# A change to a kernel

A Trainium2 kernel in raw Bass. Each change is traced through the code before it is run; then its result is given, and at the end why.

## The inputs

From the reference program:

~~~python
D_MODEL = 1024
BATCH = 1
SEQ = 256
DEPTH = 1
ATT_Q_HEADS = 8
ATT_KV_HEADS = 2
ATT_HEAD_DIM = 64
WINDOW = 128
ATT_BLOCK = 128
GLA_HEADS = 4
GLA_DK = 64
GLA_DV = 128
GLA_GATE_RANK = 16
GLA_GATE_NORMALIZER = 16.0
GLA_CHUNK = 64
N_EXPERTS = 32
TOP_K = 4
D_EXPERT = 1024
SWIGLU_LIMIT = 7.0
SWIGLU_ALPHA = 1.702
MOE_BLOCK = 128
NORM_EPS = 1e-6
ATT_WIDTH = ATT_Q_HEADS * ATT_HEAD_DIM
ATT_KV_WIDTH = ATT_KV_HEADS * ATT_HEAD_DIM
GLA_K_WIDTH = GLA_HEADS * GLA_DK
GLA_V_WIDTH = GLA_HEADS * GLA_DV
MIX_WIDTH = ATT_WIDTH + GLA_V_WIDTH
IN_SPLITS = (ATT_WIDTH, ATT_KV_WIDTH, ATT_KV_WIDTH, GLA_K_WIDTH, GLA_K_WIDTH, GLA_V_WIDTH, GLA_V_WIDTH, GLA_GATE_RANK)
IN_WIDTH = 2 * ATT_WIDTH + 2 * ATT_KV_WIDTH + 2 * GLA_K_WIDTH + 2 * GLA_V_WIDTH + GLA_GATE_RANK - ATT_WIDTH
HEAD_DIM = 64
NSA_HEADS = 4
NSA_W = NSA_HEADS * HEAD_DIM
NSA_CMP_LEN = 32
NSA_CMP_STRIDE = 16
NSA_CMP_HIDDEN = 256
NSA_SEL_BLOCK = 64
NSA_TOPN = 16
NSA_WINDOW = 512
MOBA_HEADS = 4
BIG = 1e9
def setup_inputs(seed=0):
    out = dict(first_inputs(seed))
    for name, value in second_inputs(seed + 1).items():
        if name != "x":
            out[name + "_2"] = value
    for name, value in third_inputs(seed + 2).items():
        if name != "x":
            out[name + "_3"] = value
    return out
def setup_inputs(seed=0):
    import zlib
    import numpy as np
    out = dict(_drawn_inputs(seed))
    spreads = {}
    factors = {'g_post_mix': 2.821,
     'g_post_ffn': 5.619,
     'sinks': 3.042,
     'b_mlp1': 4.62,
     'b_mlp2': 5.574,
     'c_3': 8.0,
     'w_ada_3': 8.0,
     'b_ada_3': 8.0,
     'norm1_3': 8.0,
     'norm2_3': 8.0,
     'w_in_3': 8.0,
     'w_ret_o_3': 8.0,
     'q_norm_3': 8.0,
     'kv_norm_3': 8.0,
     'w_uq_3': 8.0,
     'w_ukv_3': 8.0,
     'w_mla_o_3': 8.0,
     'w_out_3': 8.0,
     'w_grp_3': 8.0,
     'b_grp_3': 64.0,
     'w_exp_3': 8.0,
     'b_exp_3': 64.0,
     'w1_3': 8.0,
     'w3_3': 8.0,
     'w2_3': 8.0,
     'final_norm_3': 7.933}
    for name, (base, spread) in spreads.items():
        noise = np.random.default_rng([zlib.crc32(name.encode()), seed]).standard_normal(out[name].shape)
        drawn = base * np.exp(spread * noise) if base else spread * noise
        out[name] = __import__('jax').numpy.asarray(drawn.astype(out[name].dtype))
    for name, factor in factors.items():
        out[name] = (out[name] * factor).astype(out[name].dtype)
    return out
~~~

## The kernel

This version passes the check below. Parts that the changes do not touch are left out, as marked.

~~~python
from contextlib import ExitStack
import numpy as np
import concourse.bass as bass
from concourse import mybir
F32 = mybir.dt.float32
ALU = mybir.AluOpType
ACT = mybir.ActivationFunctionType
AX = mybir.AxisListType
P = 128
S = 256
NT = S // P
D = 1024
KT = D // P
# ... lines 14 to 22 left out
SLAB = 4096
BANK = 512
# ... lines 25 to 39 left out
COUNT3 = END1
THROUGH3 = COUNT3 + 1
QUAD_OF = THROUGH3 + QUADS
WORK_COLUMNS = QUAD_OF + PASSES3 + 2
NIOTA = 96
# ... lines 45 to 53 stand in the diff
    ("u1T", [], 4), ("in3", [2] * 10, 0), ("gates3", [2] * 4, 0),
    ("retT", [], 4), ("reto", [2, 2], 0), ("cqT", [], 3), ("uq", [4, 4], 0), ("ukv", [8], 0),
    ("mlaT", [], 4), ("mlao", [3, 1], 0), ("mergeT", [], 4), ("out3", [3, 1], 0),
    ("u2T", [], 4), ("route3", [], 1), ("rank3", [], 1),
]
def product_plan():
    first, end, first_slab, release, product, slab = {}, {}, {}, [], 0, 0
# ... lines 61 to 67 left out
        end[name] = product
    return first, end, first_slab, release
def constants():
# ... lines 71 to 76 left out
    large = 16 + (np.log(nf / np.float32(16)) / np.float32(np.log(8.0)) * 16).astype(np.int32)
# ... lines 78 to 83 left out
    b = np.arange(P // PART)[None, :, None]
    i = np.arange(PART)[None, None, :]
    diag = ((s // PART == b) & (i >= s % PART)).reshape(P, P)
    same = np.concatenate([np.arange(P)[:, None] // (2 * m) == np.arange(P // (2 * m))[None, :] for m in NARROW], 1)
# ... lines 88 to 98 left out
    c = {
        "c_ident": np.eye(P), "c_flip": np.eye(P)[::-1], "c_window": window, "c_causal": causal, "c_onehot": onehot, "c_diag": diag, "c_same": same,
# ... lines 101 to 107 left out
GVSLOTS = 3
# ... lines 109 to 117 left out
def build(nc, I, out, rel_scratch):
    first, end, first_slab, release = product_plan()
    landed = landed_plan()
    with ExitStack() as ctx:
# ... lines 122 to 125 left out
        ring = sb("ring", [P, SLOTS, SLAB])
        X = sb("X", [P, NT, D])
        H = sb("H", [P, NT, D])
        HTY = sb("HTY", [P, SLAB])
        HT = HTY[:, 0:KT * S].rearrange("p (k s) -> p k s", k=KT)
        Y = HTY[:, KT * S:].rearrange("p (a d) -> p a d", a=NT)
        MOD = sb("MOD", [P, 6, D])
        spare = sb("spare", [P, GVSLOTS * D + 12 * S])
        GV = spare[:, 0:GVSLOTS * D].rearrange("p (v d) -> p v d", v=GVSLOTS)
        BD = spare[:, GVSLOTS * D:GVSLOTS * D + 8 * S].rearrange("p (g h s) -> p g h s", g=4, h=2)
        QL = spare[:, GVSLOTS * D + 8 * S:].rearrange("p (l c i) -> p l c i", l=len(WIDE), c=2)
# ... lines 137 to 141 left out
        ident = sb("ident", [P, P])
        window = sb("window", [P, S])
        causal = sb("causal", [P, S])
        diag, same = sb("diag", [P, P]), sb("same", [P, sum(P // (2 * m) for m in NARROW)])
        heads2 = sb("heads2", [P, 2])
        ones = sb("ones", [P, S])
        tri = sb("tri", [P, P])
        work = ctx.enter_context(nc.sbuf_tensor("work", [P, WORK_COLUMNS], mybir.dt.int32))
# ... lines 150 to 157 left out
        def shaped(v, shape):
            names = "abcd"[:len(shape)]
            if len(shape) == 1:
                return v
            return v.rearrange(f"p ({' '.join(names)}) -> p {' '.join(names)}",
                               **{k: s for k, s in zip(names, shape)})
        def carve(base, *shape):
            n = int(np.prod(shape))
            assert base + n <= 13312, (base, shape)
            return shaped(scr[:, base:base + n], shape)
        def borrow(base, *shape):
            n = int(np.prod(shape))
            assert D <= base and base + n <= GVSLOTS * D + 12 * S, (base, shape)
            return shaped(spare[:, base:base + n], shape)
# ... lines 172 to 176 left out
        cvec = shaped(cols[:, 0:16], (2, KT))
# ... lines 178 to 180 left out
        cmp_pe = shaped(cols[:, 32:64], (2, 16))
        csil = shaped(cols[:, 64:80], (2, KT))
# ... lines 183 to 186 left out
        att_stat = [{n: stat[:, 144 + 32 * b + 4 * i:148 + 32 * b + 4 * i]
                     for i, n in enumerate(("max", "shift", "sum", "inv", "sink"))} for b in range(2)]
# ... lines 189 to 191 left out
        product_ready, product_free = sem("product_ready"), sem("product_free")
# ... lines 193 to 195 left out
        zeros_ready, zeros_again = sem("zeros_ready"), sem("zeros_again")
# ... lines 197 to 230 left out
        lin = {n: sem("lin_" + n) for n in ("spans", "span_exp", "spans_weighed", "parts", "part_exp", "parts_weighed", "merged")}
        sS, sP, sPT = carve(6400, 4, S), carve(7424, 4, S), carve(8448, 2, 4, P)
        BIASR, BIASCR, flip = carve(6400, 8, S), carve(8448, NT, 4, NCMP), carve(8704, P)
        ada_bias = [scr[0:6 * D // P, col:col + P] for col in (6144, 5120)]
        ada_quarters = carve(6272, P), carve(5248, P)
        ada_halves = carve(6272, P), carve(6016, P)
        places = [ring[:, i, :] for i in range(SLOTS)] + [scr[:, 9216:9216 + SLAB], MOD[:, 2:6, :].rearrange("p m d -> p (m d)")]
        Q1, AV = carve(0, 4, S), carve(1024, NT, P)
        GQ, GK = carve(1280, 2, S), carve(1792, 2, S)
        GVV, GG = carve(2304, NT, BANK), carve(3328, NT, BANK)
        GA, GZ, GL, CUM = carve(4352, S), carve(4608, 2, S), carve(5120, 2, S), carve(5632, 2, S)
        XG, XS, GPT = carve(0, KT, C1), carve(256, S), carve(512, S)
        aT = carve(768, 2, P)
        m1_arrivals = [carve(1024 + SLAB * j, 2, 2 * F1) for j in range(2)]
# ... lines 245 to 254 left out
        gatesT = spare[0:E1, 4160:4416]
        b2row = spare[0:E1, 4416:5440]
        m1_slabs = [shaped(ring[:, j, :], (2, 2 * F1)) for j in range(3)] + [
            MOD[:, 1:5, :].rearrange("p (k m) d -> p k (m d)", k=2), shaped(HTY[:, :], (4, D)), carve(9216, 4, D)]
        flat_h = H.rearrange("p a d -> p (a d)")
        KL, KN = shaped(flat_h[:, 0:D], (len(WIDE), 2, P)), shaped(flat_h[:, D:2 * D], (len(NARROW), 2, S))
# ... lines 261 to 267 stand in the diff
        GN = carve(1792, NT, 12)
        KCT, BLOCKS, CHID = carve(1824, 2, S), carve(2336, 2, 16, NCMP), carve(2816, 2, 2, NCMP)
        VC = carve(2880, 64)
        CMID = carve(12032, 2, P)
        cmp_b1 = [scr[32 * (kv + 1):32 * (kv + 1) + 1, 13056:13312] for kv in range(2)]
        cw2, pww = carve(12288, 2, 2, 64), carve(12544, 2, S)
        convrow = scr[0:CONVW, 13056:13312]
        convw = carve(2944, 2, 32)
        CA, CG, CACC = carve(3520, 2, CONVW - 1 + S), carve(4096, 2, S), carve(4608, 2, S)
        CTOK, CSIL = carve(3520, NT, S), carve(4608, 2, S)
        QH, FH, IH, GH = carve(9472, 2, S), carve(9984, 2, S), carve(10496, NT, S), carve(11008, NT, S)
        HCUM, HLOG = carve(11520, 2, S), carve(4096, 2, S)
        ONSA = carve(12032, 4, 64)
        FFT = carve(0, 32, S)
        RQ, RK = carve(0, 8, S), carve(2048, 8, S)
        RV, RG = carve(4096, NT, D), carve(6144, NT, D)
        RTMP = carve(8192, 2, 4, S)
        RT = carve(8192, 4, 2, S)
        CQ, CKV, KPE = carve(10240, NT, 384), carve(11008, NT, S), carve(11520, 2, S)
        CQT, CKVT = carve(12032, 3, S), carve(12800, 2, S)
        MG1, MG2 = carve(0, NT, D), MOD[:, 0:2, :]
        QNT, QPE, KNT, VV = carve(0, 8, S), carve(2048, 2, 4, S), carve(4096, 8, S), carve(9472, NT, D)
        YM = carve(0, NT, D)
        def borrow3(base, *shape):
            return borrow(GVSLOTS * D + base, *shape)
# ... lines 293 to 308 left out
        XG3, YS3 = shaped(flat_bias[:, 0:D], (KT, SLOTS3)), flat_bias[:, D:2 * D]
        m3_slabs = [scr[:, 0:SLAB], scr[:, SLAB:2 * SLAB], scr[:, 9216:9216 + SLAB]] + [ring[:, i, :] for i in range(SLOTS)]
        m3_slabs = [shaped(v, (2, 2, 4, F3)) for v in m3_slabs[0:4]] + [shaped(v, (JOBS, D)) for v in m3_slabs[4:]]
        m3_arrivals = [shaped(v, (2, 2, 4, F3)) for v in (MOD[:, 1:5, :].rearrange("p m d -> p (m d)"), HTY)]
# ... lines 313 to 325 left out
        def bias_of(u, pair):
# ... lines 327 to 334 left out
            return m[:, k0:S].unsqueeze(1).to_broadcast([P, 2, nk])
# ... lines 336 to 351 left out
        def span_keys(i):
            m = LEVELS[i]
            if m in WIDE:
                return KL[:, i].rearrange("p c (b j) -> p c b j", j=m)
            return halves(KN[:, i - len(WIDE)], m)[0]
        def span_queries(n, i):
            m = LEVELS[i]
            v = QL[:, i] if m in WIDE else lin_tiles[n]["QN"][:, i - len(WIDE)]
# ... lines 360 to 363 left out
        def slot(s, k, n, off=0):
            return shaped(places[place(s)][:, off:off + k * n], (k, n))
# ... lines 366 to 368 left out
        def _(sp):
# ... lines 370 to 425 left out
            sp.wait_ge(product_ready, end["out1"])
# ... lines 427 to 432 left out
            sp.wait_ge(product_ready, end["route1"])
# ... lines 434 to 475 left out
            def expert_slab(q, j, dst=None, landed=None):
                dst = m3_slabs[j] if dst is None else dst
                landed = m3_landed[j] if landed is None else landed
                if j < 4:
                    k0, first_expert = 2 * BANK // 2 * (j // 2), JOBS * q + 2 * (j % 2)
                    for x, w in enumerate((w1, w3e)):
# ... lines 482 to 518 left out
        def _(pool):
# ... lines 520 to 523 left out
            def row(ap):
                return ap.partition_broadcast(P)
            def vector(v):
# ... lines 527 to 530 left out
                pool.dma_start(GV[:, v % GVSLOTS, :], row(src)).then_inc(vec_landed[v % GVSLOTS], 16)
            with nc.allow_non_contiguous_dma("short vectors"):
# ... lines 533 to 536 left out
                for i, (area, value) in enumerate(((tab[32:33, :], 1.0), (ones[:, :], 1.0), (BD[:, :, :, :], 0.0),
                                                   (KC[:, :, :], 0.0))):
                    pool.memset(area, value).then_inc(zeros_ready, 1)
                    pool.wait_ge(zeros_ready, i + 1)
# ... lines 541 to 545 left out
                const(diag[:, :], I["c_diag"])
                const(same[:, :], I["c_same"])
                const(heads2[:, :], I["c_heads2"])
                const(tri[:, :], I["c_tri"])
# ... lines 550 to 557 left out
                const(b_router, row(I["b_router"][0]))
                const(b_route3[:, 0:G3], row(I["b_grp_3"][0]))
                const(b_route3[:, G3:], row(I["b_exp_3"][0]))
                const(qn_row, row(I["q_norm_3"][0]))
                const(kvn_row, row(I["kv_norm_3"][0]))
                const(gla_norm, row(I["g_gla_norm"][0]))
                const(sinks, row(I["sinks"][0]))
                const(conv_g, row(I["conv_ln_g_2"][0]))
                const(conv_b, row(I["conv_ln_b_2"][0]))
                const(hgrn_g, row(I["hgrn_norm_g_2"][0]))
            assert n[0] == n_rel + n_consts
            pool.wait_ge(product_free, end["h1T"])
            pool.memset(KN, 0.0).then_inc(zeros_ready, 1)
            pool.wait_ge(rel_stored, 16)
            rs = rel_scratch
            pool.dma_start(BIASR, bass.AP(rs.tensor, 0, [[1, P], [BANK, 8], [1, S]])).then_inc(rel_landed, 16)
            with nc.allow_non_contiguous_dma("every sixteenth distance"):
                for t in range(NT):
                    for h in range(4):
# ... lines 577 to 582 stand in the diff
                pool.wait_ge(early_landed[j], 16 + 16)
                pool.sem_inc(moved[j], 1)
            pool.wait_ge(m1["counted"], 1)
            with pool.Fori(1, E1) as e:
                through = pool.value_load(work[0:1, bass.ds(e + (THROUGH - 1), 1)], min_val=1, max_val=PASSES)
# ... lines 588 to 620 left out
        def _(pe):
            done = [0]
            def bank():
                if done[0] >= PBANKS:
                    pe.wait_ge(product_free, done[0] - PBANKS + 1)
                return ps[:, done[0] % PBANKS, :]
            def close(mm):
                mm.then_inc(product_ready, 1)
                done[0] += 1
# ... lines 630 to 635 left out
            def turn(src, ready=None):
                for a in range(NT):
                    if ready is not None:
                        pe.wait_ge(ready, a + 1)
                    for half in range(2):
                        b = bank()
                        for k in range(4):
                            mm = pe.transpose(b[:, P * k:P * (k + 1)], src[:, a, P * (4 * half + k):P * (4 * half + k + 1)],
                                              ident[:, :])
                        close(mm)
            def tokens(rhs, width, lhs=HT, nk=KT, tiles=range(NT)):
                if width * NT <= BANK:
                    b = bank()
                    for a in range(NT):
                        mm = mm_k(b[:, a * width:(a + 1) * width], lambda k: lhs[:, k, P * a:P * (a + 1)], rhs, nk)
                    close(mm)
                else:
                    for a in tiles:
                        b = bank()
                        close(mm_k(b[:, 0:width], lambda k: lhs[:, k, P * a:P * (a + 1)], rhs, nk))
            def features(cols_of, rhs=HT, nk=KT, m=P):
                b = bank()
                for i, c in enumerate(cols_of):
# ... lines 659 to 665 left out
                close(mm)
# ... lines 667 to 685 left out
            def modulation(name, j, i):
                mod_parts(first_slab[name] + i - (4 if name == "ada1b" else 0), j, i)
                mod_spread(done[0], ada_quarters[j])
            def mod_parts(s, j, i):
                weights(s)
                w = slot(s, KT, BANK)
                b = bank()
# ... lines 693 to 697 left out
                for t in range(4):
                    mm = pe.matmul(b[32 * t:32 * (t + 1), 0:P], ident[0:n, 4 * i + t:4 * i + t + 1].to_broadcast([n, 32]), ada_bias[j],
                                   start=False, stop=True)
                close(mm)
            def mod_spread(parts, quarters):
                pe.wait_ge(product_free, parts)
                b = bank()
                for t in range(4):
                    mm = pe.matmul(b[:, P * t:P * (t + 1)], ident[:, 32 * t:32 * t + 1].to_broadcast([P, P]), quarters,
                                   start=True, stop=True)
                close(mm)
# ... lines 709 to 733 left out
            def attend(u):
# ... lines 735 to 738 left out
                for kt in range(-(-nk // P)):
                    n = min(P, nk - P * kt)
                    for h in range(4):
                        mm = pe.transpose(ps[0:n, 6 + kt, P * h:P * (h + 1)], sP[:, h, P * kt:P * kt + n], ident[:, :])
# ... lines 743 to 753 left out
            def attention(u0, u1, between=lambda i: None):
                scores(u0)
                for u in range(u0, u1):
                    if u + 1 < u1:
                        scores(u + 1)
# ... lines 759 to 765 stand in the diff
                        for i in range(PART):
                            mm = pe.matmul(b[:, 0:8 * PART].rearrange("p (t h i) -> p t h i", t=NT, h=4)[:, tile, 2 * pair:2 * pair + 2, i],
                                           LD[:, pair, i, P * tile:P * (tile + 1)], heads2[:, :], start=True, stop=True)
                close(mm)
                pe.wait_ge(lin["spans_weighed"], n + 1)
                heads = [slice(64 * h, 64 * h + 64) for h in range(2)]
                for h in range(2):
                    b = bank()
                    for j in range(len(NARROW)):
                        for tile in range(NT):
                            for pair in range(2):
                                c = (P // 2) * ((NT * j + tile) * 2 + pair)
                                mm = pe.matmul(b[:, c:c + P // 2], KN[heads[h], j, pair, P * tile:P * (tile + 1)],
                                               lin_tiles[n]["QN"][heads[h], j, pair, P // 2 * tile:P // 2 * (tile + 1)], start=True, stop=True)
                    close(mm)
                for h in range(2):
                    b = bank()
                    r = slice(64 * h, 64 * h + 1)
                    pe.matmul(b[:, :].rearrange("p (c n) -> p c n", c=2), BD[r, 0, 1 - h, 0:P], ones[r, :].unsqueeze(1).to_broadcast([1, 2, S]),
                              start=True, stop=False, skip_group_check=True)
                    for i in range(1, len(WIDE)):
                        m = WIDE[i]
                        for block in range(S // (2 * m)):
                            tile, row = divmod(2 * m * block, P)
                            for pair in range(2):
                                c = P * (2 * tile + pair) + row + m
                                mm = pe.matmul(b[row:row + m, c:c + m], KL[heads[h], i, pair, m * block:m * (block + 1)],
                                               QL[heads[h], i, pair, m * block:m * (block + 1)], start=False, stop=True, skip_group_check=True)
                    close(mm)
                for h in range(2):
                    b = bank()
                    for pair in range(2):
                        mm = pe.matmul(b[:, P * pair:P * (pair + 1)], KL[heads[h], 0, pair, :], QL[heads[h], 0, pair, :], start=True, stop=True)
                    close(mm)
            def linear_outputs(n, v, dv):
                for a in range(NT):
                    pe.wait_ge(lin["merged"], NT * n + a + 1)
                    b = bank()
                    for h in range(4):
                        for kt in range(a + 1):
                            w = AT[0][:, h, P * a:P * (a + 1)] if kt == 0 else AT[1][:, h, :]
                            mm = pe.matmul(b[:, h * dv:(h + 1) * dv], w, v[:, kt, h * dv:(h + 1) * dv], start=kt == 0, stop=kt == a)
                    close(mm)
            pe.wait_ge(first_landed, 16 * n_first)
            pe.wait_ge(cond_ready, 1)
            parts = [0] * 4
            for x in range(5):
                if x < 4:
                    mod_parts(first_slab["ada1a"] + x, 0, first_gains[x])
                    parts[x] = done[0]
                if x >= 1:
                    mod_spread(parts[x - 1], ada_halves[(x - 1) % 2])
            pe.wait_ge(rel_consts_landed, 16 * n_rel)
            pe.wait_ge(zeros_ready, 4)
            b = bank()
            close(pe.matmul(b[0:8, :], tab, onehot, start=True, stop=True))
# ... lines 822 to 845 left out
            b = bank()
# ... lines 847 to 849 left out
                mm = pe.matmul(b[:, S * c:S * (c + 1)], wgu[:, P * c:P * (c + 1)], GA[0:16, :], start=True, stop=True)
            close(mm)
            pe.wait_ge(rel_landed, 16 * (1 + 4 * NT))
            for i in range(4):
                b = bank()
# ... lines 855 to 865 stand in the diff
            turn(Y)
            pe.wait_ge(product_free, end["mix1T"])
            wide_by_tile("out1")
            turn(H, h2_ready)
            pe.wait_ge(product_free, end["h2T"])
            tokens(lambda k: wr1[:, k, :], E1)
            pe.wait_ge(m1["masked"], 1)
            b = bank()
            for a in range(NT):
                pe.matmul(b[:, E1 * a:E1 * (a + 1)], tri[:, :], MASK[:, a, :], start=True, stop=a == 0)
# ... lines 876 to 879 left out
            close(mm)
            def sum_bank(a, half):
                return ps[:, 4 + 2 * a + half, :]
            def start_sums():
                pe.wait_ge(gates_ready, 1)
                for a in range(NT):
                    mm = pe.transpose(ps[0:E1, 7, P * a:P * (a + 1)], GT[:, a, :], ident[:, :])
# ... lines 887 to 902 left out
            def turn_tokens(n):
                pe.wait_ge(m1["slots_read"], n + 1)
                for i in range(2):
                    mm = pe.transpose(ps[:, 3, P * i:P * (i + 1)], XS[:, i:S:2], ident[:, :])
                mm.then_inc(m1["turn_tokens"], 1)
            def back(n):
                pe.wait_ge(m1["pick_back"], n + 1)
                for a in range(NT):
                    mm = pe.transpose(ps[:, 2, S + P * a:S + P * (a + 1)], PICKG[:, a, :, :].rearrange("p t c -> p (t c)"),
                                      ident[:, :])
# ... lines 913 to 932 left out
            def turn_hidden(n):
                pe.wait_ge(m1["hidden"], n + 1)
                pe.wait_ge(m1["back_read"], n + 1)
                for i in range(2):
                    mm = pe.transpose(ps[:, 2, P * i:P * (i + 1)], aS[:, i:S:2], ident[:, :])
# ... lines 938 to 951 left out
            def scatter(n, last=False):
                pe.wait_ge(m1["down_read"], n + 1)
                for a in range(NT):
                    for half in range(2):
                        r = slice(2 * C1 * half, 2 * C1 * (half + 1))
# ... lines 957 to 975 left out
            pe.wait_ge(product_free, end["rank1"])
# ... lines 977 to 1219 left out
            def back(n):
                pe.wait_ge(m3["pick_back"], n + 1)
                pe.wait_ge(m3["turn_read"], n + 1)
                for a in range(NT):
                    mm = pe.transpose(ps[:, 1, S + P * a:S + P * (a + 1)], PICKG3[:, a, :], ident[:, :])
# ... lines 1225 to 1251 left out
        def _(act):
# ... lines 1253 to 1255 left out
            def step(ins):
                ins.then_inc(act_step, 1)
                steps[0] += 1
                act.wait_ge(act_step, steps[0])
            def product():
                g = done[0]
                act.wait_ge(product_ready, g + 1)
                done[0] += 1
                return ps[:, g % PBANKS, :]
            def read(dst, src, func=ACT.Copy, **kw):
                act.activation(dst, src, func, **kw).then_inc(product_free, 1)
            def two(b, n=S):
                return b[:, 0:2 * n].rearrange("p (c n) -> p c n", c=2)
# ... lines 1269 to 1296 left out
            def attention(u0, u1, between=lambda i: None):
                for u in range(u0, u1):
# ... lines 1299 to 1303 left out
                    if kind == "window":
                        act.activation(st["sink"], st["sink"], ACT.Exp)
                    for h in range(4):
                        ins = act.activation(sP[:, h, 0:nk], sS[:, h, 0:nk], ACT.Exp, bias=st["shift"][:, h:h + 1],
# ... lines 1308 to 1315 left out
                    act.activation(sPT[0:n, 0:kts, :, :].rearrange("p k h q -> p k (h q)"), ps[0:n, 6:6 + kts, :], ACT.Copy)\
                        .then_inc(att["turned_copied"], 1)
            def decays(n):
                act.wait_ge(lin["spans"], n + 1)
                act.activation(KL, KL, ACT.Exp)
                for i in range(len(WIDE), len(LEVELS)):
# ... lines 1322 to 1328 stand in the diff
                for h in range(2):
                    read(NP[:, :, h:4:2, :], product().rearrange("p (l c n) -> p l c n", l=len(NARROW) * NT, c=2))
                for h in range(2):
                    b = product()
                    act.activation(AT[0][:, h:4:2, 0:P], two(b[:, 0:S], P), ACT.Copy)
                    read(AT[1][:, h:4:2, :], two(b[:, S:2 * S], P))
                for h in range(2):
                    read(AT[0][:, h:4:2, P:S], two(product(), P))
# ... lines 1337 to 1339 left out
            def log_sigmoid_part(dst, src):
                step(act.activation(dst, src, ACT.Abs))
                step(act.activation(dst, dst, ACT.Exp, scale=-1.0))
# ... lines 1343 to 1363 left out
            read(GQ[:, :, :], two(product()), scale=0.125)
            read(GK[:, :, :], two(product()))
# ... lines 1366 to 1371 left out
            b = product()
            act.activation(GZ[:, 0, :], b[:, 0:S], ACT.Identity, bias=b_gate[:, 0:1])
            read(GZ[:, 1, :], b[:, S:2 * S], ACT.Identity, bias=b_gate[:, 1:2])
            act.wait_ge(product_free, end["gate1"])
            log_sigmoid_part(GL[:, :, :], GZ[:, :, :])
# ... lines 1377 to 1389 stand in the diff
            turned()
            wide_by_tile(H, 2)
            turned()
            read(LOGITS1[:, :, 4:], two(product(), E1))
            act.wait_ge(route_shift, 1)
            act.activation(LX[:, :, :], LX[:, :, :], ACT.Exp).then_inc(route_exp, 1)
# ... lines 1396 to 1408 left out
            def gate(n):
                act.wait_ge(m1["glu"], n + 1)
                act.activation(sig, glu, ACT.Sigmoid, scale=1.702).then_inc(m1["sig"], 1)
# ... lines 1412 to 1466 left out
            act.activation(FH[:, :, :], FH[:, :, :], ACT.Sigmoid, scale=-1.0).then_inc(keep_ready, 1)
# ... lines 1468 to 1476 left out
            def between_units(i):
                modulation(1, i)
                if i == 2:
                    decays(1)
                if i == 5:
                    linear_products(1)
# ... lines 1483 to 1546 left out
            act.activation(LE[:, :, :], LE[:, :, :], ACT.Exp).then_inc(route_exp, 1)
# ... lines 1548 to 1575 left out
            for a in range(NT):
                act.wait_ge(m3["sum"], a + 1)
                step(act.activation(Y[:, a, :].rearrange("p (c n) -> p c n", c=2), ps[:, 4 + 2 * a:6 + 2 * a, :], ACT.Square,
                                    scale=1.0 / 32.0, accum_out=var[:, a:a + 1]))
                act.activation(std[:, a:a + 1], var[:, a:a + 1], ACT.Sqrt, bias=small_eps).then_inc(out_root, 1)
        @block.vector
        def _(dve):
# ... lines 1583 to 1585 left out
            def step(ins):
                ins.then_inc(dve_step, 1)
                steps[0] += 1
                dve.wait_ge(dve_step, steps[0])
            def tell(ins, signal, value):
                ins.then_inc(signal, 1)
                dve.wait_ge(signal, value)
# ... lines 1593 to 1599 left out
            def moments(src, i):
                n = src.shape[-1]
                parts = -(-n // BANK)
                for c in range(parts):
                    step(dve.bn_stats(bnst[:, 6 * c:6 * c + 6], src[:, BANK * c:min(n, BANK * (c + 1))]))
                step(dve.bn_aggr(moment[:, 2 * i:2 * i + 2], bnst[:, 0:6 * parts]))
# ... lines 1606 to 1615 left out
            def both(v):
                return v.unsqueeze(1).to_broadcast([P, NT, v.shape[-1]])
            def gain_scale(scale):
                m = MOD[:, scale, :]
# ... lines 1620 to 1622 left out
            def rms_modulate_tile(src, shift, scale, ready, a):
                moments(src[:, a, :], a)
                inverse_roots(1, 1e-6, square=True, first=a)
                step(dve.scalar_tensor_tensor(H[:, a, :], src[:, a, :], rstd[:, a:a + 1], MOD[:, scale, :], ALU.mult, ALU.mult))
# ... lines 1627 to 1643 left out
            def center_scale(dst, src, i):
                step(dve.tensor_scalar(dst, src, moment[:, 2 * i:2 * i + 1], rstd[:, i:i + 1], ALU.subtract, ALU.mult))
            def add_layer_norm(src, ready, after=lambda a: None):
                for a in range(NT):
# ... lines 1648 to 1652 left out
                    ins = dve.scalar_tensor_tensor(X[:, a, :], X[:, a, :], moment[:, 2 * a:2 * a + 1], gain, ALU.subtract, ALU.mult)
# ... lines 1654 to 1658 left out
            def shift(u):
# ... lines 1660 to 1672 left out
                if kind == "window":
                    sink = sinks[:, 4 * grp:4 * grp + 4]
                    step(dve.tensor_tensor(st["max"], st["max"], sink, ALU.max))
                    step(dve.tensor_tensor(st["sink"], sink, st["max"], ALU.subtract))
                tell(dve.tensor_scalar(st["shift"], st["max"], FLOOR, -1.0, ALU.max, ALU.mult), att["shift"], u + 1)
            def finish(u):
# ... lines 1679 to 1694 left out
                tell(dve.tensor_tensor(ONSA if add else dst, o, st["inv"].unsqueeze(2).to_broadcast([P, 4, width]), ALU.mult),
# ... lines 1696 to 1698 left out
            def attention(u0, u1, between=lambda i: None):
                shift(u0)
                for u in range(u0, u1):
                    if u + 1 < u1:
                        shift(u + 1)
# ... lines 1704 to 1721 stand in the diff
                return x[:, pair, :].unsqueeze(1).to_broadcast([P, PART, S])
            ld4 = [LD[:, pair].rearrange("p i (g s) -> p i g s", s=PART) for pair in range(2)]
            def parts(n, cum):
# ... lines 1725 to 1737 stand in the diff
                for tile in range(NT):
                    a = AT[tile][:, :, 0:P]
                    shape = [P, 4, P // PART, PART]
                    t = tmp.rearrange("p (h g j) -> p h g j", h=4, j=PART)
                    step(dve.tensor_tensor(t, lin_tiles[n]["diag"][:, tile].unsqueeze(2).to_broadcast(shape),
                                           diag.rearrange("p (g j) -> p g j", j=PART).unsqueeze(1).to_broadcast(shape), ALU.mult))
                    ag = a.rearrange("p h (g j) -> p h g j", j=PART)
                    step(dve.tensor_tensor(ag, ag, t, ALU.add))
                    first_block = 0
                    for i, m in enumerate(NARROW):
                        blocks = P // (2 * m)
                        t = tmp[:, 0:2 * P].rearrange("p (h b j) -> p h b j", h=4, j=m)
                        step(dve.tensor_tensor(t, NP[:, NT * i + tile].rearrange("p h (b j) -> p h b j", j=m),
                                               same[:, first_block:first_block + blocks].unsqueeze(1).unsqueeze(3).to_broadcast([P, 4, blocks, m]),
                                               ALU.mult))
                        ar = a.rearrange("p h (b t j) -> p h b t j", t=2, j=m)[:, :, :, 1, :]
                        ins = dve.tensor_tensor(ar, ar, t, ALU.add)
                        step(ins) if m > PART else tell(ins, lin["merged"], NT * n + tile + 1)
                        first_block += blocks
            def head_norm(n, o, gate, width, ready):
                squares = lin_tiles[n]["squares"]
                step(dve.tensor_tensor(squares, o, o, ALU.mult))
                step(dve.tensor_reduce(var[:, 0:8], squares.rearrange("p a (h d) -> p (a h) d", h=4), AX.X, ALU.add))
# ... lines 1761 to 1765 left out
                step(dve.tensor_tensor(oh, oh, rstd[:, 0:8].rearrange("p (a h) -> p a h", a=NT).unsqueeze(3).to_broadcast([P, NT, 4, width]),
                                       ALU.mult))
                tell(dve.tensor_tensor(o, o, gate, ALU.mult), mix_ready, ready)
            def log_sigmoid_sums(n, z, part, cum, factor):
                dve.wait_ge(loglog_ready, n)
                for c in range(2):
                    ins = dve.scalar_tensor_tensor(part[:, c, :], z[:, c, :], 0.0, part[:, c, :], ALU.min, ALU.subtract)
# ... lines 1773 to 1785 left out
            for a in range(NT):
                step(dve.scalar_tensor_tensor(H[:, a, :], X[:, a, :], rstd[:, a:a + 1], MOD[:, 1, :], ALU.mult, ALU.mult))
            dve.wait_ge(product_free, end["ada1a"])
            for a in range(NT):
                tell(dve.tensor_tensor(H[:, a, :], H[:, a, :], MOD[:, 0, :], ALU.add), h1_ready, a + 1)
# ... lines 1791 to 1808 stand in the diff
            gain_gate(2)
            gain_scale(4)
            for a in range(NT):
                dve.wait_ge(product_free, end["out1"] - 2 * (NT - 1 - a))
                add_gated_norm_tile(H, 2, a)
                rms_modulate_tile(X, 3, 4, h2_ready, a)
            step(dve.memset(LOGITS1[:, :, 0:4], 1.0e30))
            dve.wait_ge(product_free, end["route1"])
# ... lines 1817 to 1821 left out
            tell(dve.tensor_tensor(LX[:, :, :], LOGITS1[:, :, 4:], TOPL[:, :, 4:5].to_broadcast([P, NT, E1]), ALU.subtract), route_shift, 1)
            def picked(n):
                shape = [P, NT, C1]
                tell(dve.tensor_tensor(PICK[:, :, :], both(iota[:, 0:C1]), rcur.unsqueeze(2).to_broadcast(shape), ALU.is_equal),
                     m1["pick"], n + 1)
            def pick(e, offset, n, astep):
                astep(dve.tensor_copy(gcur.unsqueeze(2), GT[:, :, bass.ds(e, 1)]))
                astep(dve.tensor_scalar(rcur.unsqueeze(2), EPLACE[:, :, bass.ds(e, 1)], offset, None, ALU.subtract))
                picked(n)
            def pick_back(n):
                shape = [P, NT, STRIPS1, C1]
                tell(dve.tensor_tensor(PICKG[:, :, :, :], PICK.unsqueeze(2).to_broadcast(shape),
                                       gcur.unsqueeze(2).unsqueeze(3).to_broadcast(shape), ALU.mult), m1["pick_back"], n + 1)
            far = 65536.0
            dve.wait_ge(product_free, end["rank1"])
# ... lines 1837 to 1840 left out
            step(dve.tensor_copy(rcur.unsqueeze(2), EPLACE[:, :, 0:1]))
# ... lines 1842 to 1845 left out
            step(dve.tensor_tensor(EMORE, count.unsqueeze(2).to_broadcast(shape), ESTEPS.unsqueeze(1).to_broadcast(shape), ALU.is_gt))
# ... lines 1847 to 1853 left out
            ended = through.unsqueeze(1).to_broadcast(shape)
            listed = WORK[:, OF_PASS:]
            for i in range(2):
                number = iota[:, half * i:half * (i + 1)].unsqueeze(2).to_broadcast(shape)
# ... lines 1858 to 1865 left out
            tell(dve.tensor_tensor(GT[:, :, :], GT[:, :, :], moment[:, 2:2 + NT].unsqueeze(2).to_broadcast([P, NT, E1]),
                                   ALU.mult), gates_ready, 1)
            step(dve.tensor_copy(gcur.unsqueeze(2), GT[:, :, 0:1]))
            def activation(n, astep):
                dve.wait_ge(m1["up"], n + 1)
                tell(dve.tensor_scalar(glu, ps[:, 0, 0:BANK:2], 7.0, None, ALU.min), m1["glu"], n + 1)
                tell(dve.tensor_scalar(lin1, ps[:, 0, 1:BANK:2], 7.0, -7.0, ALU.min, ALU.max), m1["up_read"], n + 1)
                dve.wait_ge(m1["sig"], n + 1)
                astep(dve.tensor_tensor(sig, sig, glu, ALU.mult))
                tell(dve.scalar_tensor_tensor(aS, lin1, 1.0, sig, ALU.add, ALU.mult), m1["hidden"], n + 1)
            step(dve.tensor_tensor(START1, through, EPASS, ALU.subtract))
            step(dve.scalar_tensor_tensor(EPLACE, START1.unsqueeze(1).to_broadcast([P, NT, E1]), float(C1), EPLACE, ALU.mult, ALU.add))
# ... lines 1878 to 1904 left out
            for kv in range(2):
                for r in range(2):
                    for jh in range(2):
                        hs = slice(64 * r, 64 * r + 64)
                        ins = dve.tensor_tensor(
                            BLOCKS[hs, kv, 8 * jh:8 * jh + 8, :], kct[hs, kv, :, jh:jh + NCMP, r],
                            cmp_pe[hs, kv, 8 * jh:8 * jh + 8].unsqueeze(2).to_broadcast([64, 8, NCMP]), ALU.add)
# ... lines 1912 to 1979 left out
            for h in range(2):
                hs = slice(64 * h, 64 * h + 64)
# ... lines 1982 to 2146 left out
~~~

## The check

Each version is built for the chip and then run in the instruction-level simulator with its race detector on. The run must end, and the outputs must be finite and agree with the reference within bounds. A version can fail by a data race, a semaphore race, a deadlock, NaN or inf, wrong values, a read of memory that it has not written, or a refusal by the build. The simulator fills memory that was never written with NaN and refuses most reads of bytes that still belong to an earlier tile.

## Change 1, to the kernel above

~~~diff
--- before.py
+++ after.py
@@ -45,9 +45,11 @@
 PART = 4
 WIDE, NARROW = (128, 64, 32, 16), (8, 4)
 LEVELS = WIDE + NARROW
+CENTERED = 32
+LEVELS_OF = (WIDE[:3], LEVELS)
 STAGES = [
     ("ada1a", [2] * 4, 0), ("rel", [], 1), ("h1T", [], 4), ("in1", [2, 3, 2, 2, 2], 0), ("gate1", [], 1), ("flip", [], 5),
-    ("ada1b", [2] * 6, 7), ("ada1c", [2] * 2, 2), ("mix1T", [], 4), ("out1", [3, 1], 0), ("h2T", [], 4), ("route1", [], 1), ("rank1", [], 1),
+    ("ada1b", [2] * 6, 4), ("ada1c", [2] * 2, 2), ("mix1T", [], 4), ("out1", [3, 1], 0), ("h2T", [], 4), ("route1", [], 1), ("rank1", [], 1),
     ("x1T", [], 4), ("convw", [], 1), ("in2", [4, 3, 2, 2, 2, 2], 0), ("cmp2", [1, 1], 3), ("ada3", [2] * 6, 7), ("ada3b", [2] * 2, 3),
     ("ada3c", [2] * 3, 1), ("ada3d", [2], 0), ("pw2", [], 1), ("mix2T", [], 4), ("out2", [3, 1], 0), ("y2T", [], 4), ("ff1", [2] * 8, 0),
     ("ff2", [1] * 8, 0),
@@ -261,7 +263,9 @@
         LD = shaped(HTY[:, 0:8 * S], (2, PART, S))
         AT = shaped(flat_h[:, D:2 * D], (4, S)), shaped(HTY[:, D:D + 4 * P], (4, P))
         NP = shaped(HTY[:, 0:D], (len(NARROW) * NT, 4, P // 2))
-        lin_tiles = [{"QN": carve(10496, 2, 2, P), "tmp": carve(11008, 4 * P), "squares": carve(11520, NT, BANK), "diag": carve(12544, NT, 4, PART)},
+        QB, KB, INCL = carve(10496, 2, S), shaped(HTY[:, D + 4 * P:2 * D], (2, S)), carve(11008, P).bitcast(mybir.dt.int32)
+        NB = shaped(HTY[:, 0:D], (2, NT, 2, P))
+        lin_tiles = [{"squares": carve(11520, NT, BANK)},
                      {"QN": carve(5376, 2, 2, P), "tmp": carve(5888, 4 * P), "squares": carve(5888, NT, S), "diag": carve(3008, NT, 4, PART)}]
         Q2, QM = carve(0, 2, S), carve(512, 2, S)
         VS, VW, VM = carve(1024, NT, 64), carve(1152, NT, 64), carve(1280, NT, S)
@@ -577,6 +581,8 @@
                         pool.dma_start(BIASCR[:, t, h, :], bass.AP(rs.tensor, 159 - P * t + BANK * h, [[1, P], [16, NCMP]]))\
                             .then_inc(rel_landed, 16)
             vector(3)
+            pool.wait_ge(product_free, end["in1"])
+            pool.memset(AT[1], 0.0).then_inc(zeros_ready, 1)
             pool.wait_ge(h2_ready, NT)
             pool.dma_start(b2row, I["b_mlp2"][0]).then_inc(moe1_params_landed, 16)
             for j in range(2):
@@ -759,7 +765,7 @@
                     between(u - u0)
                     attend(u)
             def linear_products(n):
-                pe.wait_ge(lin["parts_weighed"], n + 1)
+                pe.wait_ge(lin["parts_weighed"], 1)
                 b = bank()
                 for tile in range(NT):
                     for pair in range(2):
@@ -855,11 +861,33 @@
                 close(pe.matmul(b, flip, BIASR[:, 2 * i:2 * i + 2, :], start=True, stop=True))
             b = bank()
             close(pe.matmul(b[:, 0:NT * 4 * NCMP], flip, BIASCR, start=True, stop=True))
+            def centered_products():
+                pe.wait_ge(lin["spans_weighed"], 1)
+                for h in range(2):
+                    hs = slice(64 * h, 64 * h + 64)
+                    b = bank()
+                    for tile in range(NT):
+                        for pair in range(2):
+                            c, t = P * (2 * tile + pair), slice(P * tile, P * (tile + 1))
+                            mm = pe.matmul(b[:, c:c + P], KB[hs, pair, t], QB[hs, pair, t], start=True, stop=True)
+                            for i in range(1, len(LEVELS_OF[0])):
+                                m = LEVELS_OF[0][i]
+                                for row in range(0, P, 2 * m):
+                                    n = m * (P * tile + row) // (2 * m)
+                                    mm = pe.matmul(b[row:row + m, c + row + m:c + row + 2 * m], KL[hs, i, pair, n:n + m],
+                                                   QL[hs, i, pair, n:n + m], start=True, stop=True)
+                    close(mm)
+                for h in range(2):
+                    hs = slice(64 * h, 64 * h + 64)
+                    b = bank()
+                    for pair in range(2):
+                        mm = pe.matmul(b[:, P * pair:P * (pair + 1)], KL[hs, 0, pair, :], QL[hs, 0, pair, :], start=True, stop=True)
+                    close(mm)
             def rest_of_modulation(i):
+                if i == 2:
+                    centered_products()
                 for x in range(2):
                     modulation("ada1b", 0, 4 + 2 * i + x)
-                if i == 2:
-                    linear_products(0)
             attention(0, n_window, rest_of_modulation)
             linear_outputs(0, GVV, P)
             pe.wait_ge(mix_ready, 1)
@@ -1322,7 +1350,7 @@
                     act.activation(span_keys(i), span_keys(i), ACT.Exp)
                 act.activation(QL, QL, ACT.Exp)
                 act.activation(lin_tiles[n]["QN"], lin_tiles[n]["QN"], ACT.Exp).then_inc(lin["span_exp"], 1)
-                act.wait_ge(lin["parts"], n + 1)
+                act.wait_ge(lin["parts"], 1)
                 act.activation(LD, LD, ACT.Exp).then_inc(lin["part_exp"], 1)
             def linear_products(n):
                 read(lin_tiles[n]["diag"].rearrange("p t h i -> p (t h i)"), product()[:, 0:8 * PART])
@@ -1377,13 +1405,24 @@
             for i in range(4):
                 read(BIAS[:, 2 * i:2 * i + 2, :], two(product()))
             read(BIASC[:, :, :, :].rearrange("p t h n -> p (t h n)"), product()[:, 0:NT * 4 * NCMP])
+            def centered_decays():
+                act.wait_ge(lin["spans"], 1)
+                act.activation(KL[:, 0:3], KL[:, 0:3], ACT.Exp)
+                act.activation(QL[:, 0:3], QL[:, 0:3], ACT.Exp)
+                act.activation(KB, QB, ACT.Exp, scale=-1.0)
+                act.activation(QB, QB, ACT.Exp).then_inc(lin["span_exp"], 1)
+            def centered_products():
+                for h in range(2):
+                    read(NB[:, h], product().rearrange("p (t c n) -> p t c n", t=NT, c=2))
+                for h in range(2):
+                    read(AT[0][:, h:4:2, P:S], two(product(), P))
             def rest_of_modulation(i):
+                if i == 1:
+                    centered_decays()
+                if i == 2:
+                    centered_products()
                 modulation(0, 4 + 2 * i)
                 modulation(0, 5 + 2 * i)
-                if i == 1:
-                    decays(0)
-                if i == 2:
-                    linear_products(0)
             attention(0, n_window, rest_of_modulation)
             linear_outputs(Y[:, :, BANK:], P)
             root(8)
@@ -1704,18 +1743,22 @@
                     between(u - u0)
                     finish(u)
             def spans(n, cum):
-                for i, m in enumerate(LEVELS):
+                for i, m in enumerate(LEVELS_OF[n]):
                     left, right = halves(cum, m)
                     last = left[:, :, :, m - 1:m].to_broadcast([P, 2, S // (2 * m), m])
                     step(dve.tensor_tensor(span_keys(i), last, left, ALU.subtract))
                     ins = dve.tensor_tensor(span_queries(n, i), right, last, ALU.subtract)
-                    step(ins) if m > PART else tell(ins, lin["spans"], n + 1)
+                    step(ins) if m != LEVELS_OF[n][-1] else tell(ins, lin["spans"], n + 1)
             def weigh_spans(n, q, k):
                 dve.wait_ge(lin["span_exp"], n + 1)
-                for i, m in enumerate(LEVELS):
+                for i, m in enumerate(LEVELS_OF[n]):
                     step(dve.tensor_tensor(span_keys(i), span_keys(i), halves(k, m)[0], ALU.mult))
                     ins = dve.tensor_tensor(span_queries(n, i), span_queries(n, i), halves(q, m)[1], ALU.mult)
-                    step(ins) if m > PART else tell(ins, lin["spans_weighed"], n + 1)
+                    step(ins) if n == 0 or m > PART else tell(ins, lin["spans_weighed"], n + 1)
+            def weigh_centered():
+                weigh_spans(0, GQ, GK)
+                step(dve.tensor_tensor(KB, KB, GK, ALU.mult))
+                tell(dve.tensor_tensor(QB, QB, GQ, ALU.mult), lin["spans_weighed"], 1)
             def later(x, pair):
                 return x[:, pair, :].rearrange("p (g i) -> p i g", i=PART).unsqueeze(3).to_broadcast([P, PART, S // PART, PART])
             def earlier(x, pair):
@@ -1725,13 +1768,13 @@
                 for pair in range(2):
                     step(dve.tensor_tensor(ld4[pair], later(cum, pair), earlier(cum, pair).rearrange("p i (g s) -> p i g s", s=PART),
                                            ALU.subtract))
-                tell(dve.tensor_scalar(LD, LD, 0.0, None, ALU.min), lin["parts"], n + 1)
+                tell(dve.tensor_scalar(LD, LD, 0.0, None, ALU.min), lin["parts"], 1)
             def weigh_parts(n, q, k):
-                dve.wait_ge(lin["part_exp"], n + 1)
+                dve.wait_ge(lin["part_exp"], 1)
                 for pair in range(2):
                     step(dve.tensor_tensor(ld4[pair], ld4[pair], later(q, pair), ALU.mult))
                     ins = dve.tensor_tensor(LD[:, pair], LD[:, pair], earlier(k, pair), ALU.mult)
-                    step(ins) if pair == 0 else tell(ins, lin["parts_weighed"], n + 1)
+                    step(ins) if pair == 0 else tell(ins, lin["parts_weighed"], 1)
             def merge(n, products):
                 dve.wait_ge(product_free, products)
                 tmp = lin_tiles[n]["tmp"]
@@ -1791,18 +1834,28 @@
             dve.wait_ge(consts_landed, 16 * n_consts)
             dve.wait_ge(zeros_ready, 5)
             log_sigmoid_sums(1, GZ, GL[:, :, :], CUM, 1.0 / 16.0)
+            def centered(x):
+                return x.rearrange("p c (b j) -> p c b j", j=CENTERED)
+            def merge_centered():
+                dve.wait_ge(product_free, end["ada1b"] - 4)
+                dve.wait_ge(zeros_ready, 6)
+                shape = [P, 2, 2, P]
+                for tile in range(NT):
+                    a = AT[tile][:, :, 0:P].rearrange("p (c h) n -> p h c n", h=2)
+                    tell(dve.copy_predicated(a, INCL.unsqueeze(1).unsqueeze(1).to_broadcast(shape), NB[:, :, tile]), lin["merged"], tile + 1)
             def between_windows(i):
                 if i == 0:
+                    middle = centered(CUM)[:, :, :, CENTERED // 2 - 1:CENTERED // 2].to_broadcast([P, 2, S // CENTERED, CENTERED])
+                    step(dve.tensor_tensor(centered(QB), centered(CUM), middle, ALU.subtract))
                     spans(0, CUM)
-                    parts(0, CUM)
+                    step(dve.tensor_tensor(INCL, tri[:, :], ident[:, :], ALU.add))
                 if i == 1:
+                    weigh_centered()
+                if i == 2:
                     gh = GG.rearrange("p a (h d) -> p a h d", h=4)
                     step(dve.tensor_tensor(gh, gh, gla_norm.unsqueeze(1).unsqueeze(1).to_broadcast([P, NT, 4, P]), ALU.mult))
-                if i == 2:
-                    weigh_parts(0, GQ, GK)
-                    weigh_spans(0, GQ, GK)
                 if i == 3:
-                    merge(0, end["ada1b"])
+                    merge_centered()
             attention(0, n_window, between_windows)
             dve.wait_ge(product_free, end["ada1c"])
             head_norm(0, Y[:, :, BANK:], GG[:, :, :], P, 1)
~~~

### Trace

1. The hunks, in order.
   - Constants: `CENTERED`, `LEVELS_OF`; the extra count of `ada1b` goes from 7 to 4.
   - Tiles: `QB` scr 10496..11008, `INCL` scr 11008..11136 as int32, `KB` HTY 1536..2048, `NB` HTY 0..1024. Layer 0 loses `QN`, `tmp`, `diag`.
   - Pool: memset of `AT[1]` (HTY 1024..1536) after `in1`, with a sixth `zeros_ready`.
   - PE: `parts_weighed` wait becomes 1. `centered_products` (4 banks) runs before the modulations at i == 2; `linear_products(0)` ran after them.
   - ACT: `parts` wait 1; `centered_decays` and `centered_products` come before the modulations.
   - DVE: `spans` and `weigh_spans` by `LEVELS_OF[n]`, `weigh_centered`, part signals at 1, `merge_centered` with `copy_predicated`.

2. Do the semaphore values still line up?
   - `spans`: layer 0 tells 1 at m = 32, layer 1 tells 2 at m = 4.
   - `span_exp`: `centered_decays` gives 1, `decays(1)` gives 2.
   - `spans_weighed`: every layer 0 operation in `weigh_spans` is a `step`; `weigh_centered` tells 1, layer 1 tells 2.
   - `parts`, `part_exp` and `parts_weighed` now occur for layer 1 only, from 0 to 1, and all their waits are 1.
   - `merged`: 1 and 2 from the new merge, then `NT * n + tile + 1` = 3 and 4.
   These agree.

3. Is the algebra of the blocks right? Levels 128, 64 and 32 leave the diagonal 32-blocks. For m = 32, row = 0 or 64 writes rows row..row+32, columns row+32..row+64. For m = 64, row = 0 writes rows 0..64, columns 64..128. The source start is n = (128*tile + row)/2, which at tile 1, row 64 is 96, and block 3 of 32 starts at 96. The upper off-diagonal blocks of each 128 tile are thereby replaced. `AT[0][..., P:S]` comes from level 128. The centre cancels between `QB` and `KB` in one 32-block. Values agree.

4. Are the PSUM writes legal? Each bank keeps one `hs`, so one row group. Output partitions start at 0 or 64. Every matmul is `start=True, stop=True` and nothing accumulates afterwards, so cleared bits over the bank do no harm. The later matmul overwrites the earlier one's data, and the Trainium skill's TensorE page states that matmuls start and complete in program order. Closed.

5. Who fills the triangle's other half before linear_outputs reads it? `AT[0]` is flat_h 1024..2048, the same bytes as `KN`, zeroed by Pool (`zeros_ready` 5). Layer 0 no longer writes `KN`. `AT[1]` is zeroed by the new memset after `product_free >= end["in1"]`, when the HT readers of in1 are finished; `merge_centered` waits for 6. `copy_predicated` writes only s <= i, since `tri + ident` is nonzero there. `NB[:, :, tile]` has shape [P, h, c, P], and `(c h)` gives head 2c+h, matching `h:4:2`. The mask is int32 and all operands are in SBUF.

6. Do the new tiles overlap live ones? `NB` (0..1024), `AT[1]` (1024..1536) and `KB` (1536..2048) are disjoint within HT, whose last readers precede. `Y` starts at 2048. `squares` at 11520 is clear of `INCL`. ACT reads `QB` for `KB` before exponentiating `QB` in place. Next, DVE at i == 1 waits on `span_exp` before using them. Closed.

7. Do product numbers agree on PE, ACT and DVE? Let base be the count where `ada1b` begins. A modulation is two products: `mod_parts` and `mod_spread`. i = 0 and 1 give base+1..base+8. At i == 2 the centered products are base+9..base+12, and the modulations of slabs 4 and 5 are base+13..base+16. ACT follows the same order. end["ada1b"] = base + 12 + 4 = base+16, so `end["ada1b"] - 4` = base+12 covers exactly the centered reads. Totals agree.

8. Does the weight ring still agree with that order? `product_plan` returns `release` next to `end`, built from each stage's slab list and its extra count. The old PE order put the seven extras after all six slabs: `modulation` twice, then `linear_products(0)`. Stage `ada1c`, `[2] * 2, 2`, puts its two linear outputs after its slabs. In layer 1, ACT's `between_units` calls `modulation(1, i)` and then `linear_products(1)` at i == 5, again last in `("ada3", [2] * 6, 7)`. The printed stages thus follow one layout: slabs first, extras after. The loop body, lines 61 to 67, is left out.

9. Under that layout the release of slabs 4 and 5 is base+10 and base+12. The actual weight reads are in `mod_parts`, products base+13 and base+15. The numbers are four too low for these two slabs. For slabs 0 to 3 the releases base+2, 4, 6, 8 remain right. The diff lowers the total to 4 but changes nothing in how a slab of `ada1b` gets its release.

10. Is there a slab that refills those slots on that count? `m1_slabs` takes ring slots `range(3)`. `m3_slabs` has three scr places plus the ring; two down-weight slabs after four up slabs make six, so SLOTS = 3 fits. The other places, scr 9216.. and MOD[2:6], are in use in this stretch (`QB` at 10496, MOD being produced). With three slots, slab 4's slot is refilled by the second slab of `ada1c` and slab 5's by the first of `out1`. The DMA would be let go at base+10, when the second centered product has finished, while PE reads the old weights at base+13. No other wait among the printed lines holds the refill back. The SP lines for it are left out.

11. Does anything else close it? `weights(s)` on PE orders the arrival of slab s before its read, not the next arrival after it. PE program order places base+13 after base+10 and cannot hold an SP DMA. The old order had the read of slab 4 at base+9, covered by base+10.

12. Remaining places: Pool's added wait on `end["in1"]` stands before `h2_ready` and needs nothing from the merge, so no cycle appears. exp of `QB` spans 16 steps of decay divided by 16, so overflow is unlikely.

13. Weighing: signals, algebra and tiles hold. The one disagreement is between the moved centered products and the release counts of the last two `ada1b` slabs. It would let a weight DMA overwrite a ring slot that nothing orders after PE's read, so a data race is the forecast. It depends on the unprinted body of `product_plan`.

Verdict before the run: it fails with a data race (chance of passing: 42 in 100).

### Result

The version failed with a data race.

~~~text
RaceCondition: Single-core race (core 0)
WRITE(ring) without proper synchronization with prior op WRITE(ring) that updates slab_landed2 to 64, but this WRITE only waited on slab_landed2 >= 48. Both are SDMA packets (numbered per (queue, engine) ring, over the whole run, in the order their producers registered them): prior is packets on HWDGE queue of SP (qSPDynamicHW) engines 0,1,2,3,4,5,6,7,8,9,10,11,12,13,14,15 (#18 on engine 0); current is packets on HWDGE queue of SP (qSPDynamicHW) engines 0,1,2,3,4,5,6,7,8,9,10,11,12,13,14,15 (#21 on engine 0): same ring (engine 0), but no packet from #18 up to (not including) #21 carries DMB or [cut]
Prior Instruction I-79 :  SP DMACopy wait:S[product_ready]>=34 out=[dt.float32@ring_set+8192:[[12288, 128], [512, 8], [1, 512]]] in=[dt.float32@in_w_ada_set+4096:[[6144, 1024], [1, 1], [1, 512]]] queue=qSPDynamicHW mode=Copy oob_is_err=True cce_op=AluOpType.bypass single_packet=False ant_dge_precooked=False  update:S[slab_landed2]+=16
Current Instruction I-85 :  SP DMACopy wait:S[product_ready]>=40 out=[dt.float32@ring_set+8192:[[12288, 128], [512, 8], [1, 512]]] in=[dt.float32@in_w_ada_set+5632:[[6144, 1024], [1, 1], [1, 512]]] queue=qSPDynamicHW mode=Copy oob_is_err=True cce_op=AluOpType.bypass single_packet=False ant_dge_precooked=False  update:S[slab_landed2]+=16
~~~

## Trying a fix

Steps 8 to 10 found it: I-85, `ada1c`'s second slab (column 5632), waits for base+10 = 40; base is 30. I-79's slab (column 4096) is first read at product 43, behind its `slab_landed2` 64. A repair must put the four extras after all six slabs.

~~~diff
--- before.py
+++ after.py
@@ -885,8 +885,8 @@
                     close(mm)
             def rest_of_modulation(i):
+                for x in range(2):
+                    modulation("ada1b", 0, 4 + 2 * i + x)
                 if i == 2:
                     centered_products()
-                for x in range(2):
-                    modulation("ada1b", 0, 4 + 2 * i + x)
             attention(0, n_window, rest_of_modulation)
             linear_outputs(0, GVV, P)
@@ -1420,8 +1420,8 @@
                 if i == 1:
                     centered_decays()
+                modulation(0, 4 + 2 * i)
+                modulation(0, 5 + 2 * i)
                 if i == 2:
                     centered_products()
-                modulation(0, 4 + 2 * i)
-                modulation(0, 5 + 2 * i)
             attention(0, n_window, rest_of_modulation)
             linear_outputs(Y[:, :, BANK:], P)
@@ -1838,5 +1838,5 @@
                 return x.rearrange("p c (b j) -> p c b j", j=CENTERED)
             def merge_centered():
-                dve.wait_ge(product_free, end["ada1b"] - 4)
+                dve.wait_ge(product_free, end["ada1b"])
                 dve.wait_ge(zeros_ready, 6)
                 shape = [P, 2, 2, P]
~~~

Slabs 4 and 5 are then read at products 39 and 41, under releases 40 and 42, and the centered products become 43 to 46. PE and ACT move together, and `merge_centered` now waits for all 46. PE issues them before `attend(2)`, so the merge at i == 3 closes no cycle. The total stays 16. The remaining risk is a second fault in the predicated copy or later code, which the first run did not reach. Chance of passing: 85 in 100.

The patched version passed the check.

The pass confirms the cure: centered products follow all six slab reads, so each release again comes after its read, though the patched version was not run on a chip. "A repair must put the four extras after all six slabs" is too strong: releases moved to 43 and 45 would do. Release 42 rests on left-out lines. The centered products' place before the modulations of slabs 4 and 5 is given up.

## Why change 1 failed

From code and message: a refill has to be ordered after the product that read the slab. The message pairs two writes: with the wait for 40, I-85 is ordered only after `slab_landed2` >= 48, since PE's wait for 64 stands before product 43. Before the change `linear_products(0)` came last, so product 39 read this slab under release 40.

The Trainium skill's DMA page says that within one queue of one DMA engine descriptors start in order, but a later one may finish its write before an earlier one. A chip could overwrite weights before the matmul reads them (not run).

The trace in hindsight. The forecast was right. Steps 7 to 11 decided it, and they hold: the message bears out the release of 40 and the refill by the second `ada1c` slab. Steps 8 to 10 rested on the left-out body of `product_plan` and the left-out SP lines. For this slot the message settles the release number and shows no later product wait on the refill. The ring stride 12288 = 3·4096 confirms three slots. The like fault on the slab that the trace calls slab 5 (release 42, read 45) was not reported by the first run. In the patched version that slab is read at product 41, ahead of the release.

To carry over. When products move ahead of weight loads' readers in a stage whose slot releases come from a product-count table, recompute each slab's release number against the product that really reads it. Stage totals that agree do not show that the releases inside are right.
